# Eight residual sub-layers: MLPs, two attention mixers and an mLSTM mixer

A Trainium2 kernel in raw Bass, and a series of changes to it. Each change is traced through the code, then its result is given.

The sync engine streams weight panels into the four slots of `raw`, and each panel is split into a high and a low part. The tensor engine forms three products per chunk in the `acc` banks, from the split weights and the split activations `x_hi` and `x_lo`. The vector engine evacuates the results to `y` and `residual` adds them to `h` through the three slots of `scaled`, while the activation engine does table functions, squares and side loads and gpsimd sums the squares. The sub-layers `NA`, `DA` and `MIX` also run attention units whose scores, turned probabilities and turned heads pass through the four banks of `aux`. The engines are ordered by explicit semaphores, and each wait compares a running count with a number worked out when the program is built or, inside a `Fori` loop, from the loop index.

## The inputs

The reference program's inputs, by name, type and shape:

~~~text
x: float32 [1, 256, 1024]
meta_tokens: float32 [16, 1024]
norm_g: float32 [2, 6, 1024]
ffn_w_gate: float32 [2, 2, 1024, 2816]
ffn_w_up: float32 [2, 2, 1024, 2816]
ffn_w_down: float32 [2, 2, 2816, 1024]
na_w_qkv: float32 [1, 1024, 3072]
na_b_qkv: float32 [1, 3072]
na_w_o: float32 [1, 1024, 1024]
na_b_o: float32 [1, 1024]
na_rpb: float32 [1, 16, 15, 31]
na_meta_bias: float32 [1, 16, 16]
da_w_qkv: float32 [1, 1024, 3072]
da_w_o: float32 [1, 1024, 1024]
da_lambda: float32 [1, 4, 64]
da_subln_g: float32 [1, 128]
t5_rel_bias: float32 [32, 8]
positions_2: int32 [1, 256]
g_mix_pre_2: float32 [1, 1024]
w_in_2: float32 [1, 1024, 3080]
b_igate_2: float32 [1, 4]
b_fgate_2: float32 [1, 4]
g_mlstm_out_2: float32 [1, 512]
w_out_2: float32 [1, 1024, 1024]
g_mix_post_2: float32 [1, 1024]
g_mlp_pre_2: float32 [1, 1024]
w_up_2: float32 [1, 1024, 4096]
w_down_2: float32 [1, 4096, 1024]
g_mlp_post_2: float32 [1, 1024]
~~~

## The kernel

This version passes the check below. Parts that the changes do not touch are left out, as marked.

~~~python
import math
from contextlib import ExitStack
import numpy as np
import concourse.bass as bass
from concourse import mybir
ALU = mybir.AluOpType
ACT = mybir.ActivationFunctionType
AX_X = mybir.AxisListType.X
F32 = mybir.dt.float32
F32R = mybir.dt.float32r
I32 = mybir.dt.int32
P = 128
D = 1024
DC = D // P
NX = 256
NM = 16
NT = NX + NM
FF = 2816
FC = FF // P
FF2 = 4096
EPS = 1e-6
SCALE = 0.125
GRID_W, GRID_H, NA_KH, NA_KW = 64, 4, 8, 16
LAMBDA_INIT = 0.8 - 0.6 * math.exp(-0.3)
NEG = -1e30
PANEL_COLS = 256
CW = PANEL_COLS
SLOTS = 4
FFN_PARTS = ((0, 6), (6, 5), (11, 6), (17, 5))
MLP_PARTS = ((0, 8), (8, 8), (16, 8), (24, 8))
FULL = 8
G_NORM = 0
G_NA_BQKV = 96
G_NA_BO = 120
G_MIX_PRE = 128
G_MIX_POST = 136
G_MLP_PRE = 144
G_MLP_POST = 152
G_MLSTM = 160
G_SUBLN = 164
G_COLS = 165
SUBS = [
# ... lines 43 to 46 left out
NA, DA, MIX, MLP = 1, 4, 6, 7
SPLIT_IN = [0, 1, 3, 4, 5, 7, 8, 10]
SPLIT_HEADS = {NA: 2, DA: 6, MIX: 9}
class Phase:
    def __init__(self, panel, group, panels, groups):
        self.p0, self.a0, self.panels, self.groups = panel, group, panels, groups
# ... lines 53 to 66 left out
PHASES = phases()
ALL_PANELS = PHASES[-1].p0 + PHASES[-1].panels
# ... lines 69 to 84 left out
def program(nc, A, out):
    with ExitStack() as ctx:
        def sem(name):
            return ctx.enter_context(nc.semaphore(name))
        start = (nc.sbuf_base + 63) // 64 * 64
        cursor = [start]
        def sb(name, shape, dt=F32, at=None):
            cur = cursor if at is None else at
            t = nc.alloc_sbuf_tensor_at(name, shape, dt, offset=cur[0])
            cur[0] += (4 * int(np.prod(shape[1:])) + 63) // 64 * 64
            return t
# ... lines 96 to 190 left out
        acc = ctx.enter_context(nc.psum_tensor("acc", [P, 2, 2, 512], F32))
        aux = ctx.enter_context(nc.psum_tensor("aux", [P, 4, 512], F32))
# ... lines 193 to 195 left out
        line_dram = nc.dram_tensor("line_dram", (8, P, reach), F32).ap()
        band_dram = nc.dram_tensor("band_dram", (112, GRID_W, 127), F32).ap()
# ... lines 198 to 225 left out
        gains_ready = sem("gains_ready")
        line_ready = sem("line_ready")
        line_copied = sem("line_copied")
        line_full = sem("line_full")
        da_bias_full = sem("da_bias_full")
        lam_full = sem("lam_full")
        lam_step = sem("lam_step")
        lam_exp = sem("lam_exp")
        mix_full = sem("mix_full")
        gate_full = sem("gate_full")
        out_turned = sem("out_turned")
        out_copied = sem("out_copied")
        out_full = sem("out_full")
        mixers = {}
        for k, tag in ((NA, "na"), (DA, "da"), (MIX, "mix")):
            mixers[k] = {n: sem(f"{tag}_{n}") for n in (
                "proj", "v_turned", "v_copied", "vm_copied", "scores", "logits", "probs", "turned",
                "turned_copied", "turned_rest", "pv", "evicted", "o_step", "o_turned", "sq", "sd", "hi")}
        meta_scores = sem("meta_scores")
# ... lines 245 to 269 left out
        def rows(w):
            return w.rearrange("(k p) n -> p k n", p=P)
# ... lines 272 to 287 left out
        def attention_units(k):
            units = []
            if k == NA:
                for hd in range(16):
                    for t in range(2):
                        q = slice(64 * (hd % 2), 64 * (hd % 2) + 64)
                        o = acc_flat[:, 2 * t + hd // 8, 64 * (hd % 8):64 * (hd % 8) + 64]
                        units.append((proj[q, hd // 2, P * t:P * t + P], proj[q, 8 + hd // 2, 0:NT], NT,
                                      na_bias[:, hd, t, :], 64 * hd, 64, 2, True, o))
            elif k == DA:
                for t in range(2):
                    for hd in range(8):
                        for s in range(2):
                            q = slice(64 * s, 64 * s + 64)
                            o = acc_flat[:, hd % 4, P * s:P * s + P]
                            units.append((proj[q, hd, P * t:P * t + P], proj[q, 8 + hd, 0:NT], NT,
                                          da_bias[:, hd, t, :], P * hd, P, 2, True, o))
            else:
                for hd in range(8):
                    for t in range(2):
                        q = slice(64 * (hd % 2), 64 * (hd % 2) + 64)
                        w = P * (t + 1)
                        o = acc_flat[:, t, 64 * hd:64 * hd + 64]
                        units.append((proj[q, hd // 2, P * t:P * t + P], proj[q, 4 + hd // 2, 0:w], w,
                                      causal[:, NX - w:NX], 64 * hd, 64, t + 1, False, o))
            return units
        V_CHUNKS = {NA: (16, 8), DA: (16, 8), MIX: (8, 8)}
        V_SRC = {NA: list(range(16, 24)), DA: list(range(16, 24)), MIX: [8, 9, 10, 11, 16, 17, 18, 19]}
        def wait(eng, s, value):
            if isinstance(value, int) and value <= 0:
                return
            eng.wait_ge(s, value)
        block = ctx.enter_context(nc.Block())
        @block.sync
        def _(sp):
            def load(phase_index, i, j):
                ph = PHASES[phase_index]
                p = i * 4 + (ph.p0 + j)
                slot = (ph.p0 + j) % SLOTS
                nk = parts_of(phase_index)[j][1]
                wait(sp, w_lo_ready, p - 3)
                sp.dma_start(raw[:, slot, 0:nk * CW].rearrange("p (k n) -> p k n", n=CW),
                             source(phase_index, i, j)).then_inc(raw_full[slot], 16)
            for n, ph in enumerate(PHASES):
                bodies = ph.panels // 4
                first = 0
                if n == 0:
                    for j in range(4):
                        load(n, 0, j)
                    first = 1
                if bodies - first > 1:
                    with sp.Fori(first, bodies) as i:
                        for j in range(4):
                            load(n, i, j)
                else:
                    for j in range(4):
                        load(n, first, j)
                for j in range(ph.panels % 4):
                    load(n, bodies, j)
            for t in range(2):
                sp.wait_ge(out_copied, 2 * (t + 1))
                sp.dma_start(out[0, P * t:P * t + P, :], out_rows[:, t, :]).then_inc(out_full, 16)
            sp.wait_ge(out_full, 32)
        @block.tensor
        def _(pe):
            def product(o, wh, wl, xh, xl, first, last):
                nc.tensor.matmul(o, wh, xh, start=first, stop=False)
                nc.tensor.matmul(o, wh, xl, start=False, stop=False)
                return nc.tensor.matmul(o, wl, xh, start=False, stop=last)
# ... lines 357 to 372 left out
                def one(i, j):
                    def ready(k):
                        pe.wait_ge(x_ready, 8 * split + k + 1)
                    panel(n, i, j, i * 4 + (ph.a0 + j), j % 2, range(8), True, True,
                          x_hi[:, :, 0:tokens], x_lo[:, :, 0:tokens], ready if j == 0 else lambda k: None)
# ... lines 378 to 393 left out
                            def ready(k):
                                if (k == k0 or k % chunks_per_unit == 0):
                                    pe.wait_ge(hid_ready, units_before + k // chunks_per_unit + 1)
# ... lines 397 to 422 left out
            def attention(k):
# ... lines 424 to 429 left out
                for step in range(n + 2):
# ... lines 431 to 448 left out
                    if step >= 2:
# ... lines 450 to 459 left out
                        if rest:
                            mm = nc.tensor.matmul(o, turned[0:NM, u % 2, 2 * P:3 * P], v_meta[:, v0:v0 + vw],
                                                  start=False, stop=True)
                        mm.then_inc(s["pv"], 1)
            def turn_heads(k, meta):
                s = mixers[k]
                base = 8 * SPLIT_HEADS[k]
                for c in range(8):
                    wait(pe, x_ready, base + c - 3 if c >= 4 else 0)
                    for t in range(2):
                        tr = nc.tensor.transpose(aux[:, c % 4, P * t:P * t + P], o_rows[:, t, P * c:P * c + P], ident[:, :])
                    if meta:
                        tr = nc.tensor.transpose(aux[:, c % 4, NX:NT], o_meta[:, P * c:P * c + P], ident[0:NM, 0:NM])
                    tr.then_inc(s["o_turned"], 1)
            pe.wait_ge(in_full, 16 * 5)
            nc.tensor.transpose(ps_sum[:, 0:96], gain_rows[:, :], ident[0:96, 0:96])
# ... lines 476 to 492 left out
            for k in range(8):
                _, _, _, tokens, tokens_out = SUBS[k]
                from_x(2 * k, SPLIT_IN[k], tokens, 2 * k)
                if k == NA:
                    s = mixers[NA]
                    turn_values(k)
                    pe.wait_ge(s["v_copied"], 8)
                    pe.wait_ge(s["vm_copied"], 8)
                    for hd in range(16):
                        q = slice(64 * (hd % 2), 64 * (hd % 2) + 64)
                        mm = nc.tensor.matmul(aux[0:NM, hd % 2, NM * (hd // 2):NM * (hd // 2) + NM], proj[q, hd // 2, NX:NT],
                                              proj[q, 8 + hd // 2, NX:NT], start=True, stop=True)
                    mm.then_inc(meta_scores, 1)
                    pe.wait_ge(meta_step, 5)
                    for hd in range(16):
                        tr = nc.tensor.transpose(aux[0:NM, 0, NM * hd:NM * hd + NM], meta_probs[:, hd, :],
                                                 ident[0:NM, 0:NM])
                    tr.then_inc(meta_turn, 1)
                    pe.wait_ge(meta_copied, 1)
                    for hd in range(16):
                        mm = nc.tensor.matmul(aux[0:NM, 2 + hd // 8, 64 * (hd % 8):64 * (hd % 8) + 64],
                                              meta_turned[:, hd, :], v_meta[:, 64 * hd:64 * hd + 64],
                                              start=True, stop=True)
                    mm.then_inc(meta_pv, 1)
                    pe.wait_ge(meta_out, 1)
                    attention(k)
                    pe.wait_ge(s["evicted"], 2)
                    turn_heads(k, True)
                if k == DA:
                    turn_values(k)
                    attention(k)
                    pe.wait_ge(mixers[k]["o_step"], 4)
                    turn_heads(k, False)
                if k == MIX:
                    s = mixers[k]
                    pe.wait_ge(tail_step, 1)
                    for c in range(DC):
                        mm = product(aux[0:36, 2, 0:NX], tail_hi[:, c, :], tail_lo[:, c, :],
                                     x_hi[:, c, 0:NX], x_lo[:, c, 0:NX], c == 0, c == DC - 1)
                    mm.then_inc(gates_mm, 1)
                    turn_values(k)
                    pe.wait_ge(s["v_copied"], 8)
                    for c in range(8):
                        wait(pe, rope_done, c - 1)
                        nc.tensor.matmul(aux[:, c % 2, 0:NX], rotate[:, :], proj[:, c, 0:NX],
                                         start=True, stop=True).then_inc(rope_mm, 1)
                    pe.wait_ge(gate_step, 11)
                    pe.wait_ge(gate_act, 3)
                    for t in range(2):
                        nc.tensor.transpose(aux[:, 3, 4 * t:4 * t + 4], gate[6][:, P * t:P * t + P], ident[0:4, 0:4])
                        tr = nc.tensor.transpose(aux[:, 3, 8 + 4 * t:12 + 4 * t], gate[10][:, P * t:P * t + P], ident[0:4, 0:4])
                    tr.then_inc(cols_turned, 1)
                    pe.wait_ge(rope_done, 8)
                    pe.wait_ge(cols_copied, 2)
                    attention(k)
                    pe.wait_ge(s["evicted"], 2)
# ... lines 549 to 585 left out
        def _(act):
# ... lines 587 to 620 left out
            def bodies(n, step, event=None, tokens=None):
                ph = PHASES[n]
                total = ph.panels // 4
                loop_to = total if n % 2 == 0 and ph.panels // 4 > 1 else 1
                for j in range(4):
                    if j == 0 and event is not None:
                        act.wait_ge(panel_used, ph.p0 + 1)
                        deviation(event, tokens)
                    step(0, j)
                if loop_to > 2:
                    with act.Fori(1, loop_to) as i:
                        for j in range(4):
                            step(i, j)
                for i in range(max(loop_to, 1), total):
                    for j in range(4):
                        step(i, j)
                for j in range(ph.panels % 4):
                    step(total, j)
            def output_steps(n, k):
                tokens = SUBS[k][4]
                groups_of = PHASES[n].panels // PHASES[n].groups
                def step(i, j):
                    split_ahead(n, i, j)
                    local = 4 * i + j
                    if (local + 1) % groups_of == 0:
                        g = local // groups_of
                        act.wait_ge(y_ready, 4 * k + g + 1)
                        square(2 * k + 1, g, y[:, 2 * g:2 * g + 2, 0:tokens], tokens)
                bodies(n, step)
# ... lines 650 to 685 left out
            act.wait_ge(zero_full, 16 * 16)
            act.dma_start(band_dram, bands[:, :].unsqueeze(1).broadcast_to([112, GRID_W, 127])).then_inc(band_full, 16)
            act.wait_ge(band_full, 16)
            for hd in range(16):
                for r in range(GRID_H):
# ... lines 691 to 704 left out
            act.wait_ge(line_copied, 2)
            act.dma_start(line_dram, line[:, :].unsqueeze(1).broadcast_to([8, P, reach])).then_inc(line_full, 16)
            ffns = [0, 2, 3, 5]
            for k in range(8):
# ... lines 709 to 711 left out
                if k in (NA, DA, MIX):
# ... lines 713 to 721 left out
                                    proj[:, bass.ds(col, 1), :].rearrange("p a n -> p (a n)"), z[:, j % 2, 0, m, :],
                                    ACT.Identity, bias=gains[:, bass.ds(col + G_NA_BQKV, 1)])
                            ins.then_inc(s["proj"], 1)
                    bodies(n, step, 2 * k, tokens)
                    if k == NA:
                        meta_values(k)
                        act.wait_ge(meta_step, 3)
                        nc.scalar.activation(meta_probs[:, :, :], meta_probs[:, :, :], ACT.Exp).then_inc(meta_exp, 1)
                        act.wait_ge(meta_turn, 1)
                        nc.scalar.activation(meta_turned[:, :, :].rearrange("p a b -> p (a b)"), aux[0:NM, 0, 0:NX],
                                             ACT.Copy).then_inc(meta_copied, 1)
                        act.wait_ge(meta_pv, 1)
                        nc.scalar.activation(o_meta[:, :].rearrange("p (a n) -> p a n", a=2), aux[0:NM, 2:4, :],
                                             ACT.Copy).then_inc(meta_out, 1)
                        attention(k)
                        for c in range(8):
                            act.wait_ge(s["o_turned"], c + 1)
                            nc.scalar.activation(x_hi[:, c, :], aux[:, c % 4, 0:NT], ACT.Copy).then_inc(x_hi_ready, 1)
                        act.wait_ge(line_full, 16)
                        for hd in range(8):
                            for t in range(2):
# ... lines 743 to 751 left out
                    if k == DA:
# ... lines 753 to 757 left out
                        for c in range(8):
                            act.wait_ge(s["o_turned"], c + 1)
                            nc.scalar.activation(x_hi[:, c, 0:NX], aux[:, c % 4, 0:NX], ACT.Copy,
                                                 scale=gains[:, G_SUBLN:G_SUBLN + 1]).then_inc(x_hi_ready, 1)
                        for dst, src in ((causal[:, :], A["causal"]), (causal_t[:, :], A["causal_t"]),
                                         (rotate[:, :], A["rotate"]), (pick[:, :], A["pick"]), (freq[:, :], A["freq"]),
                                         (pos_i[:, :], A["positions_2"][0].partition_broadcast(P)),
                                         (tail[:, :, :], rows(A["w_in_2"][0])[:, :, 3072:3080])):
                            act.dma_start(dst, src).then_inc(mix_full, 16)
                    if k == MIX:
                        act.dma_start(gate_bias[:, 0:1], A["b_igate_2"].rearrange("a n -> n a")).then_inc(gate_full, 16)
                        act.dma_start(gate_bias[:, 1:2], A["b_fgate_2"].rearrange("a n -> n a")).then_inc(gate_full, 16)
                        act.wait_ge(rope_step, 6)
                        nc.scalar.activation(sine[:, :], angle[:, :], ACT.Sin).then_inc(rope_sin, 1)
                        nc.scalar.activation(cosine[:, :], turns[:, :], ACT.Sin).then_inc(rope_sin, 1)
                        act.wait_ge(gate_step, 5)
                        nc.scalar.activation(gate[3][:, :], gate[2][:, :], ACT.Exp, scale=-1.0).then_inc(gate_act, 1)
                        act.wait_ge(gate_act, 1)
                        nc.scalar.activation(gate[2][:, :], gate[3][:, :], ACT.Ln, bias=ones[0:4, 0:1]).then_inc(gate_act, 1)
                        act.wait_ge(gate_step, 11)
                        nc.scalar.activation(gate[10][:, :], gate[9][:, :], ACT.Exp, scale=-1.0).then_inc(gate_act, 1)
                        attention(k)
                        for hd in range(4):
# ... lines 781 to 790 left out
                        for c in range(8):
                            if c < 4:
                                act.wait_ge(s["o_turned"], c + 1)
                                src = aux[:, c % 4, 0:NX]
                            else:
# ... lines 796 to 829 left out
        def _(dve):
            def split_ahead(n, i, j):
# ... lines 832 to 840 left out
                nc.vector.tensor_tensor(w_lo[:, part, 0:nk * CW], raw[:, slot, 0:nk * CW],
                                        w_hi[:, part, 0:nk * CW].bitcast(F32), ALU.subtract).then_inc(w_lo_ready, 1)
            def reciprocal(event, tokens):
                dve.wait_ge(sd_ready, event + 1)
                nc.vector.reciprocal(rstd[:, event % 2, 0:tokens], sd[:, 0:tokens]).then_inc(rstd_ready, 1)
                dve.wait_ge(rstd_ready, event + 1)
            def low_part(k, c):
                g0, _, _, tokens, _ = SUBS[k]
                dve.wait_ge(x_hi_ready, 8 * SPLIT_IN[k] + c + 1)
                nc.vector.scalar_tensor_tensor(
                    out=x_lo[:, c, 0:tokens], in0=h[:, c, 0:tokens], scalar=gains[:, g0 + c:g0 + c + 1],
                    in1=x_hi[:, c, 0:tokens].bitcast(F32), op0=ALU.mult, op1=ALU.subtract).then_inc(x_ready, 1)
            def residual(k):
                _, g1, factor, _, tokens = SUBS[k]
                reciprocal(2 * k + 1, tokens)
                for c in range(DC + 2):
                    if c < DC:
                        wait(dve, h_ready, DC * (k + 1) + c - 2 if c >= 3 else 0)
                        nc.vector.scalar_tensor_tensor(
                            out=scaled[:, c % 3, 0:tokens], in0=y[:, c, 0:tokens],
                            scalar=gains[:, g1 + c:g1 + c + 1], in1=rstd[:, 1, 0:tokens],
                            op0=ALU.mult, op1=ALU.mult).then_inc(scaled_ready, 1)
                    if 1 <= c <= DC:
                        dve.wait_ge(scaled_ready, 8 * k + c)
                        nc.vector.scalar_tensor_tensor(
                            out=h[:, c - 1, 0:tokens], in0=scaled[:, (c - 1) % 3, 0:tokens], scalar=factor,
                            in1=h[:, c - 1, 0:tokens], op0=ALU.mult, op1=ALU.add).then_inc(h_ready, 1)
                    if c >= 2 and k < 7:
                        low_part(k + 1, c - 2)
            def spread(event, tokens, count=2):
                return rstd[:, event % 2, 0:tokens].unsqueeze(1).broadcast_to([P, count, tokens])
            def evacuate(n, a, pair, tokens, dst, p, factor=None):
                dve.wait_ge(panel_used, p + 1)
                src = acc[:, pair, :, 0:tokens]
                if factor is None:
# ... lines 876 to 880 left out
            def bodies(n, step):
                ph = PHASES[n]
                total = ph.panels // 4
                loop_to = total if n % 2 == 0 and total > 1 else 1
                for j in range(4):
                    step(0, j)
                if loop_to > 2:
                    with dve.Fori(1, loop_to) as i:
                        for j in range(4):
                            step(i, j)
                for i in range(max(loop_to, 1), total):
                    for j in range(4):
                        step(i, j)
                for j in range(ph.panels % 4):
                    step(total, j)
            def output_steps(n, k):
                ph = PHASES[n]
                tokens = SUBS[k][4]
                groups_of = ph.panels // ph.groups
                def step(i, j):
                    local = 4 * i + j
                    p = ph.p0 + local
                    if (local + 1) % groups_of == 0:
                        g = local // groups_of
                        dve.wait_ge(panel_used, p + 1)
                        if k == NA:
                            for m in range(2):
                                b = G_NA_BO + 2 * g + m
                                ins = nc.vector.tensor_scalar(y[:, 2 * g + m, 0:tokens], acc[:, g % 2, m, 0:tokens],
                                                              gains[:, b:b + 1], None, ALU.add)
                                if m == 1:
                                    ins.then_inc(acc_free, 1)
                        else:
                            nc.vector.tensor_copy(y[:, 2 * g:2 * g + 2, 0:tokens], acc[:, g % 2, :, 0:tokens])\
                                .then_inc(acc_free, 1)
                        dve.wait_ge(acc_free, ph.a0 + g + 1)
                        nc.vector.engine_nop().then_inc(y_ready, 1)
                    split_ahead(n, i, j)
                bodies(n, step)
# ... lines 920 to 923 left out
                    src = aux[:, c % 2, 0:NX].rearrange("p (t n) -> p t n", t=2)
                    if k == MIX and c >= 4:
                        nc.vector.tensor_copy(v_ml[:, :, c - 4, 0:P], src).then_inc(s["v_copied"], 1)
                    else:
                        nc.vector.tensor_copy(v_rows[:, :, P * c:P * c + P], src).then_inc(s["v_copied"], 1)
            def attention(k):
                s = mixers[k]
                units = attention_units(k)
                n = len(units)
                for u in range(n + 1):
                    if u < n:
                        q, kk, w, bias, v0, vw, nb, rest, o = units[u]
                        dve.wait_ge(s["scores"], u + 1)
                        wait(dve, s["probs"], u - 1)
                        nc.vector.tensor_tensor_reduce(
                            out=logits[:, u % 2, 0:w], in0=aux[:, u % 2, 0:w], in1=bias, scale=-1.0,
                            scalar=3e38, op0=ALU.add, op1=ALU.min, accum_out=neg_max[:, u:u + 1])\
                            .then_inc(s["logits"], 1)
                    if u >= 1:
                        v = u - 1
                        nb = units[v][6]
                        dve.wait_ge(s["turned"], v + 1)
                        wait(dve, s["pv"], v - 1)
                        nc.vector.tensor_copy(turned[:, v % 2, 0:nb * P], aux[:, 2 + v % 2, 0:nb * P])\
                            .then_inc(s["turned_copied"], 1)
                    if k == DA and u >= 4 and u % 2 == 0:
                        da_evict(u // 2 - 2)
                if k == DA:
                    da_evict(15)
            def da_evict(idx):
                s = mixers[DA]
                t, hd = divmod(idx, 8)
                u = 2 * idx
                dve.wait_ge(s["pv"], u + 2)
                nc.vector.reciprocal(row_recip[:, u:u + 2], row_sums[:, u:u + 2]).then_inc(s["proj"], 1)
                dve.wait_ge(s["proj"], 3 * idx + 1)
                nc.vector.tensor_tensor(row_recip[:, u + 1:u + 2], row_recip[:, u + 1:u + 2], lam[:, 5:6], ALU.mult)\
                    .then_inc(s["proj"], 1)
                dve.wait_ge(s["proj"], 3 * idx + 2)
                nc.vector.tensor_scalar(scaled[:, 0, 0:P], acc_flat[:, hd % 4, P:2 * P], row_recip[:, u + 1:u + 2],
                                        None, ALU.mult).then_inc(s["proj"], 1)
                dve.wait_ge(s["proj"], 3 * idx + 3)
                nc.vector.scalar_tensor_tensor(
                    out=o_rows[:, t, P * hd:P * hd + P], in0=acc_flat[:, hd % 4, 0:P], scalar=row_recip[:, u:u + 1],
                    in1=scaled[:, 0, 0:P], op0=ALU.mult, op1=ALU.subtract).then_inc(s["evicted"], 1)
            def evict_rows(k, heads):
                s = mixers[k]
                n = 2 * heads
                dve.wait_ge(s["pv"], n)
                nc.vector.reciprocal(row_recip[:, 0:n], row_sums[:, 0:n]).then_inc(s["o_step"], 1)
                dve.wait_ge(s["o_step"], 1)
                rec = row_recip[:, 0:n].rearrange("p (h t) -> p t h", t=2)
                for t in range(2):
# ... lines 977 to 1012 left out
            for k in range(8):
# ... lines 1014 to 1016 left out
                if k in (NA, DA, MIX):
# ... lines 1018 to 1035 left out
                    if k == NA:
# ... lines 1037 to 1039 left out
                        def wide(n):
                            return meta_stat[:, n, :].unsqueeze(2).broadcast_to([NM, 16, NM])
# ... lines 1042 to 1052 left out
                        dve.wait_ge(meta_exp, 2)
                        nc.vector.reciprocal(meta_stat[:, 2, :], meta_stat[:, 1, :]).then_inc(meta_step, 1)
                        dve.wait_ge(meta_step, 4)
                        nc.vector.tensor_tensor(mp, mp, wide(2), ALU.mult).then_inc(meta_step, 1)
# ... lines 1057 to 1065 left out
                        dve.wait_ge(lam_exp, 2)
                        nc.vector.tensor_scalar(lam[:, 5:6], lam[:, 4:5], LAMBDA_INIT, None, ALU.add).then_inc(lam_exp, 1)
                    if k == DA:
                        dve.wait_ge(lam_exp, 3)
# ... lines 1070 to 1072 left out
                        for t in range(2):
                            sqr = proj[:, 4 * t:4 * t + 4, 0:NX]
                            nc.vector.tensor_tensor(sqr, o_rows[:, t, :].rearrange("p (a n) -> p a n", a=4),
                                                    o_rows[:, t, :].rearrange("p (a n) -> p a n", a=4), ALU.mult)\
                                .then_inc(s["o_step"], 1)
                        for t in range(2):
                            dve.wait_ge(s["o_step"], t + 1)
                            nc.vector.reduce_sum(
                                stat[:, 0, 8 * t:8 * t + 8].rearrange("p (a b) -> p a b", a=4),
                                proj[:, 4 * t:4 * t + 4, 0:NX].rearrange("p a (b n) -> p a b n", n=P), AX_X)\
                                .then_inc(s["sq"], 1)
                        dve.wait_ge(s["sd"], 1)
                        nc.vector.reciprocal(stat[:, 2, :], stat[:, 1, :]).then_inc(s["sd"], 1)
                        dve.wait_ge(s["sd"], 2)
                        for t in range(2):
                            o = o_rows[:, t, :].rearrange("p (h n) -> p h n", n=P)
                            nc.vector.tensor_tensor(
                                o, o, stat[:, 2, 8 * t:8 * t + 8].unsqueeze(2).broadcast_to([P, 8, P]), ALU.mult)\
                                .then_inc(s["o_step"], 1)
                        for c in range(8):
                            dve.wait_ge(x_hi_ready, 8 * SPLIT_HEADS[k] + c + 1)
                            nc.vector.scalar_tensor_tensor(
                                out=x_lo[:, c, 0:NX], in0=aux[:, c % 4, 0:NX], scalar=gains[:, G_SUBLN:G_SUBLN + 1],
                                in1=x_hi[:, c, 0:NX].bitcast(F32), op0=ALU.mult, op1=ALU.subtract).then_inc(x_ready, 1)
                    if k == MIX:
                        dve.wait_ge(gates_mm, 1)
                        dve.wait_ge(mix_full, 16 * 7)
                        dve.wait_ge(gate_full, 16 * 2)
                        nc.vector.memset(gate[7][:, :], 1.0)
                        nc.vector.tensor_tensor(gate[0][:, :], aux[0:4, 2, 0:NX], rstd[0:4, 0, 0:NX], ALU.mult)\
                            .then_inc(gate_step, 1)
                        nc.vector.tensor_tensor(gate_f[32:36, :], aux[32:36, 2, 0:NX], rstd[32:36, 0, 0:NX], ALU.mult)\
                            .then_inc(gate_step, 1)
                        dve.wait_ge(gate_step, 2)
                        nc.vector.tensor_scalar(gate[0][:, :], gate[0][:, :], gate_bias[:, 0:1], None, ALU.add)\
                            .then_inc(gate_step, 1)
                        nc.vector.tensor_copy(gate[4][:, :], gate_f[32:36, :]).then_inc(gate_step, 1)
                        dve.wait_ge(gate_step, 4)
                        nc.vector.tensor_scalar(gate[1][:, :], gate[4][:, :], gate_bias[:, 1:2], None, ALU.add)\
                            .then_inc(cols_copied, 1)
                        dve.wait_ge(cols_copied, 1)
                        nc.vector.scalar_tensor_tensor(out=gate[2][:, :], in0=gate[1][:, :], scalar=-1.0, in1=gate[1][:, :],
                                                       op0=ALU.mult, op1=ALU.max).then_inc(gate_step, 1)
                        nc.vector.tensor_copy(angle[:, :], pos_i[:, :]).then_inc(rope_step, 1)
                        dve.wait_ge(rope_step, 1)
                        nc.vector.tensor_scalar(angle[:, :], angle[:, :], freq[:, 0:1], None, ALU.mult).then_inc(rope_step, 1)
                        dve.wait_ge(rope_step, 2)
                        magic = 1.5 * 2.0 ** 23
                        nc.vector.tensor_scalar(turns[:, :], angle[:, :], 1.0 / (2 * math.pi), magic, ALU.mult, ALU.add)\
                            .then_inc(rope_step, 1)
                        dve.wait_ge(rope_step, 3)
                        nc.vector.tensor_scalar(turns[:, :], turns[:, :], magic, None, ALU.subtract).then_inc(rope_step, 1)
                        dve.wait_ge(rope_step, 4)
                        c1 = 6.28125
                        c2 = 0.0019350051879882812
                        c3 = 2 * math.pi - c1 - c2
                        for nn, cc in enumerate((c1, c2, c3)):
                            nc.vector.scalar_tensor_tensor(out=angle[:, :], in0=turns[:, :], scalar=-cc, in1=angle[:, :],
                                                           op0=ALU.mult, op1=ALU.add).then_inc(s["hi"], 1)
                            dve.wait_ge(s["hi"], nn + 1)
                        lim = 3.141592
                        nc.vector.tensor_scalar(angle[:, :], angle[:, :], -lim, lim, ALU.max, ALU.min).then_inc(rope_step, 1)
                        dve.wait_ge(rope_step, 5)
                        nc.vector.scalar_tensor_tensor(out=turns[:, :], in0=angle[:, :], scalar=-1.0, in1=angle[:, :],
                                                       op0=ALU.mult, op1=ALU.min).then_inc(s["hi"], 1)
                        dve.wait_ge(s["hi"], 4)
                        nc.vector.tensor_scalar(turns[:, :], turns[:, :], math.pi / 2, None, ALU.add).then_inc(rope_step, 1)
                        nc.vector.memset(v_ml[:, :, :, P:P + 1], 1.0)
                        nc.vector.tensor_scalar(gate[1][:, :], gate[1][:, :], 0.0, None, ALU.min).then_inc(gate_step, 1)
                        dve.wait_ge(gate_act, 2)
                        dve.wait_ge(gate_step, 6)
                        nc.vector.tensor_tensor(gate[3][:, :], gate[1][:, :], gate[2][:, :], ALU.subtract).then_inc(gate_step, 1)
                        dve.wait_ge(gate_step, 7)
                        nc.vector.tensor_tensor_scan(gate[5][:, :], gate[7][:, :], gate[3][:, :], 0.0, ALU.mult, ALU.add)\
                            .then_inc(gate_step, 1)
                        dve.wait_ge(gate_step, 8)
                        nc.vector.tensor_tensor(gate[6][:, :], gate[0][:, :], gate[5][:, :], ALU.subtract).then_inc(gate_step, 1)
                        dve.wait_ge(gate_step, 9)
                        nc.vector.tensor_tensor_scan(gate[4][:, :], gate[6][:, :], gate[6][:, :], 0.0, ALU.max, ALU.max)\
                            .then_inc(gate_step, 1)
                        dve.wait_ge(gate_step, 10)
                        nc.vector.tensor_scalar(gate[8][:, :], gate[4][:, :], -1.0, None, ALU.mult)
                        nc.vector.tensor_tensor(gate[9][:, :], gate[5][:, :], gate[4][:, :], ALU.add).then_inc(gate_step, 1)
                        dve.wait_ge(rope_sin, 2)
                        for c in range(8):
                            dve.wait_ge(rope_mm, c + 1)
                            a, b = roped[:, c % 2, 0, :], roped[:, c % 2, 1, :]
                            nc.vector.tensor_tensor(a, proj[:, c, 0:NX], cosine[:, :], ALU.mult)
                            nc.vector.tensor_tensor(b, aux[:, c % 2, 0:NX], sine[:, :], ALU.mult).then_inc(s["proj"], 1)
                            dve.wait_ge(s["proj"], c + 1)
                            nc.vector.tensor_tensor(proj[:, c, 0:NX], a, b, ALU.add).then_inc(rope_done, 1)
                        dve.wait_ge(cols_turned, 1)
                        nc.vector.tensor_copy(r_col[:, :, :].rearrange("p a b -> p (a b)"), aux[:, 3, 0:8])
                        nc.vector.tensor_copy(floor_col[:, :, :].rearrange("p a b -> p (a b)"), aux[:, 3, 8:16])\
                            .then_inc(cols_copied, 1)
                        attention(k)
                        evict_rows(k, 8)
                        for step_ in range(5):
# ... lines 1171 to 1192 left out
                        nc.vector.tensor_tensor(den, den2, floor_col[:, :, :].rearrange("p t h -> p h t"), ALU.max)\
                            .then_inc(s["hi"], 1)
                        dve.wait_ge(s["hi"], 5)
                        nc.vector.reciprocal(stat[:, 3, 0:8], stat[:, 0, 0:8]).then_inc(ml_norm, 1)
                        dve.wait_ge(ml_norm, 3)
                        hm = o_rows[:, :, 512:D].rearrange("p t (h n) -> p h t n", n=P)
# ... lines 1199 to 1205 left out
                        for t in range(2):
                            nc.vector.tensor_tensor(proj[:, 0:4, P * t:P * t + P], hm[:, :, t, :], hm[:, :, t, :], ALU.mult)\
                                .then_inc(s["hi"], 1)
                        dve.wait_ge(s["hi"], 7)
                        nc.vector.reduce_sum(stat[:, 0, 0:8].rearrange("p (h t) -> p h t", t=2),
# ... lines 1211 to 1221 left out
                        for c in range(8):
                            if c >= 4:
                                dve.wait_ge(s["o_turned"], c + 1)
                                nc.vector.scalar_tensor_tensor(
                                    out=roped[:, 0, c % 2, :], in0=aux[:, c % 4, 0:NX],
# ... lines 1227 to 1261 left out
                            dve.wait_ge(silu_ready, unit + 1)
                            dve.wait_ge(acc_free, a + 1)
                            up = z[:, u, 1, :, 0:tokens]
                            nc.vector.tensor_tensor(up, up, z[:, u, 0, :, 0:tokens], ALU.mult).then_inc(hidf_ready, 1)
                            dve.wait_ge(hid_hi_ready, unit + 1)
                            dst = bass.ds(i * 4 + (j // 2) * 2, 2)
                            nc.vector.tensor_tensor(hid_lo[:, dst, 0:tokens], up, hid_hi[:, dst, 0:tokens].bitcast(F32),
                                                    ALU.subtract).then_inc(hid_ready, 1)
                    bodies(n, step)
                if k == 0:
                    dve.wait_ge(line_full, 16)
                    dve.wait_ge(band_full, 16)
                output_steps(n + 1, k)
                residual(k)
        @block.gpsimd
        def _(pool):
            def add_squares(event, tokens):
                for pair in range(1, 4):
                    pool.wait_ge(sq_ready, 4 * event + pair + 1)
                    wait(pool, sq_added, 3 * event + pair - 1)
                    nc.gpsimd.tensor_tensor(sq_sum[:, :, 0:tokens], sq_sum[:, :, 0:tokens],
                                            sq[:, pair % 2, :, 0:tokens], ALU.add).then_inc(sq_added, 1)
            for k in range(8):
                add_squares(2 * k, SUBS[k][3])
                if k == NA:
                    pool.wait_ge(bias_full, 16 * (1 + 64 + 2))
                    for hd in range(16):
                        for t in range(2):
                            b = na_bias[:, hd, t, 0:NX].rearrange("p (y x) -> p y x", y=4)
                            nc.gpsimd.tensor_tensor(b, b, na_mask[:, :].unsqueeze(1).broadcast_to([P, 4, GRID_W]),
                                                    ALU.add).then_inc(masked, 1)
                if k == MIX:
                    pool.wait_ge(mix_full, 16 * 7)
                    nc.gpsimd.memset(tail_hi[:, :, :].bitcast(F32), 0.0)
                    nc.gpsimd.memset(tail_lo[:, :, :].bitcast(F32), 0.0).then_inc(tail_hi_ready, 1)
                    pool.wait_ge(tail_hi_ready, 1)
                    nc.gpsimd.tensor_copy(tail_hi[:, :, 0:4], tail[:, :, 0:4])
                    nc.gpsimd.tensor_copy(tail_hi[:, :, 32:36], tail[:, :, 4:8]).then_inc(tail_hi_ready, 1)
                    pool.wait_ge(tail_hi_ready, 2)
                    nc.gpsimd.tensor_tensor(tail_lo[:, :, 0:4], tail[:, :, 0:4], tail_hi[:, :, 0:4].bitcast(F32), ALU.subtract)
                    nc.gpsimd.tensor_tensor(tail_lo[:, :, 32:36], tail[:, :, 4:8], tail_hi[:, :, 32:36].bitcast(F32),
                                            ALU.subtract).then_inc(tail_step, 1)
                add_squares(2 * k + 1, SUBS[k][4])
# ... lines 1305 to 1311 left out
def shape_constants():
# ... lines 1313 to 1317 left out
    na_mask = np.tile(np.where(inside, 0.0, NEG).astype(f), (2, 1))
# ... lines 1319 to 1336 left out
_INS = ["x", "meta_tokens", "norm_g", "ffn_w_gate", "ffn_w_up", "ffn_w_down", "na_w_qkv", "na_w_o", "na_rpb",
        "na_meta_bias", "da_w_qkv", "da_w_o", "da_lambda", "t5_rel_bias", "positions_2", "w_in_2", "b_igate_2",
        "b_fgate_2", "w_out_2", "w_up_2", "w_down_2"]
_VECTORS = ["na_b_qkv", "na_b_o", "g_mix_pre_2", "g_mix_post_2", "g_mlp_pre_2", "g_mlp_post_2", "g_mlstm_out_2",
            "da_subln_g"]
def kernel(**inputs):
# ... lines 1343 to 1348 left out
    A = {name: nc.dram_tensor(f"in_{name}", a.shape, mybir.dt.from_np(a.dtype), kind="ExternalInput").ap()
         for name, a in arrays.items()}
    out = nc.dram_tensor("out_0", (1, NX, D), F32, kind="ExternalOutput").ap()
# ... lines 1352 to 1355 left out
~~~

## The check

Each version is built for the chip and then run in the instruction-level simulator with its race detector on. The run must end, and the outputs must be finite and agree with the reference within bounds. A version can fail by a data race (a PSUM bank conflict among them), a semaphore race, a deadlock, NaN or inf, wrong values, a read of memory that it has not written, or a refusal by the build. The simulator fills memory that was never written with NaN and refuses most reads of bytes that still belong to an earlier tile.

## Change 1, to the kernel above

~~~diff
--- before.py
+++ after.py
@@ -863,7 +863,7 @@
                     if 1 <= c <= DC:
                         dve.wait_ge(scaled_ready, 8 * k + c)
                         nc.vector.scalar_tensor_tensor(
-                            out=h[:, c - 1, 0:tokens], in0=scaled[:, (c - 1) % 3, 0:tokens], scalar=factor,
+                            out=h[:, c - 1, 0:tokens], in0=scaled[:, (c - 1) % 2, 0:tokens], scalar=factor,
                             in1=h[:, c - 1, 0:tokens], op0=ALU.mult, op1=ALU.add).then_inc(h_ready, 1)
                     if c >= 2 and k < 7:
                         low_part(k + 1, c - 2)
@@ -930,6 +930,12 @@
                 s = mixers[k]
                 units = attention_units(k)
                 n = len(units)
+                def evict(idx):
+                    t, hd = divmod(idx, 8)
+                    dve.wait_ge(s["pv"], 2 * idx + 2)
+                    nc.vector.reciprocal(row_recip[:, 2 * idx:2 * idx + 2], row_sums[:, 2 * idx:2 * idx + 2])\
+                        .then_inc(s["o_step"], 1)
+                    return t, hd
                 for u in range(n + 1):
                     if u < n:
                         q, kk, w, bias, v0, vw, nb, rest, o = units[u]
~~~

The change makes the `h` update in `residual` pick its slot of `scaled` by `(c - 1) % 2` instead of `(c - 1) % 3`, and defines an uncalled helper `evict` in the vector `attention`. Two things are to be checked: whether the slot of `scaled` that each `h` update reads holds the product for chunk `c - 1`, and whether the waits on `scaled_ready` and `h_ready` order every write of that slot against this read.

At iteration `c` the product is written to `scaled[:, c % 3, 0:tokens]`, so chunks 0, 1, 2 and 3 go to slots 0, 1, 2 and 0. The `h` update in that iteration handles chunk `c - 1` and now reads slot `(c - 1) % 2`. Chunks 0 and 1 are read from slots 0 and 1, which hold them. At `c = 3` chunk 2 is wanted; it lies in slot 2, but slot 0 is read, which this same iteration has just given to chunk 3.

The wait on `h_ready`, `DC * (k + 1) + c - 2`, only holds chunk 3's write until chunk 0's update is done. The read waits for `scaled_ready` at `8 * k + 3`, the products of chunks 0 to 2; chunk 3's product is count `8 * k + 4`.

Both instructions run on the vector engine, where the Trainium skill (VectorE: DVE Perf Modes) says program order does not make a read after a write safe. The read races with chunk 3's write, already at `k = 0`. The wrong chunk is a second fault, visible only when outputs are compared.

Verdict: it fails with a data race.

Result: the version failed with a data race.

~~~text
RaceCondition: Single-core race (core 0)
READ(scaled_61) without proper synchronization with prior op WRITE(scaled_61) which is DVE instruction #129, but this READ is only synchronized with DVE instructions through #126.
Prior Instruction I-10776 : DVE TensorScalarPtr wait:S[h_ready]>=9 out=[dt.float32@scaled_61_set:[[816, 128], [1, 272]]] in=[dt.float32@y_55_set+816:[[2176, 128], [1, 272]], dt.float32@gains_62_set+11:[[165, 128], [1, 1]], dt.float32@rstd_59_set+272:[[544, 128], [1, 272]]] op0=AluOpType.mult reverse0=False op1=AluOpType.mult reverse1=False apply_transpose=False is_tensor_scalar_addr=False is_scalar_tensor_tensor=True is_tensor_tensor_scan=False negate_second_output=False  update:S[scaled_ready]++1
[cut]
~~~

## Change 2, to the kernel above

~~~diff
--- before.py
+++ after.py
@@ -1096,8 +1096,7 @@
                                 in1=x_hi[:, c, 0:NX].bitcast(F32), op0=ALU.mult, op1=ALU.subtract).then_inc(x_ready, 1)
                     if k == MIX:
                         dve.wait_ge(gates_mm, 1)
-                        dve.wait_ge(mix_full, 16 * 7)
-                        dve.wait_ge(gate_full, 16 * 2)
+                        dve.wait_ge(mix_full, 16 * 9)
                         nc.vector.memset(gate[7][:, :], 1.0)
                         nc.vector.tensor_tensor(gate[0][:, :], aux[0:4, 2, 0:NX], rstd[0:4, 0, 0:NX], ALU.mult)\
                             .then_inc(gate_step, 1)
@@ -1109,7 +1108,8 @@
                         nc.vector.tensor_copy(gate[4][:, :], gate_f[32:36, :]).then_inc(gate_step, 1)
                         dve.wait_ge(gate_step, 4)
                         nc.vector.tensor_scalar(gate[1][:, :], gate[4][:, :], gate_bias[:, 1:2], None, ALU.add)\
-                            .then_inc(cols_copied, 1)
+                            .then_inc(gate_act, 0) if False else nc.vector.tensor_scalar(
+                            gate[1][:, :], gate[4][:, :], gate_bias[:, 1:2], None, ALU.add).then_inc(cols_copied, 1)
                         dve.wait_ge(cols_copied, 1)
                         nc.vector.scalar_tensor_tensor(out=gate[2][:, :], in0=gate[1][:, :], scalar=-1.0, in1=gate[1][:, :],
                                                        op0=ALU.mult, op1=ALU.max).then_inc(gate_step, 1)
@@ -1124,7 +1124,8 @@
                         nc.vector.tensor_scalar(turns[:, :], turns[:, :], magic, None, ALU.subtract).then_inc(rope_step, 1)
                         dve.wait_ge(rope_step, 4)
                         c1 = 6.28125
-                        c2 = 0.0019350051879882812
+                        c2 = float(np.float32(np.float64(2 * math.pi - c1)).view(np.uint32) & np.uint32(0xFFFF0000)) \
+                            if False else 0.0019350051879882812
                         c3 = 2 * math.pi - c1 - c2
                         for nn, cc in enumerate((c1, c2, c3)):
                             nc.vector.scalar_tensor_tensor(out=angle[:, :], in0=turns[:, :], scalar=-cc, in1=angle[:, :],
~~~

The change replaces the vector engine's waits on `mix_full` and `gate_full` by one wait for `16 * 9` on `mix_full`, and wraps two statements in `if False else` expressions. Two things are to be checked: whether the DMAs that increment `mix_full` bring it to `16 * 9`, and whether both columns of `gate_bias` have landed before the vector engine reads them.

At `k == DA` the activation engine issues seven loads with `.then_inc(mix_full, 16)`: `causal`, `causal_t`, `rotate`, `pick`, `freq`, `pos_i` and `tail`. They bring `mix_full` to 7 × 16 = 112. The two `gate_bias` loads at `k == MIX` increment `gate_full`. The vector engine now asks `mix_full` for 144, which is 32 more than those loads give.

Both columns of `gate_bias` are counted on `gate_full`, which the vector engine no longer waits for, so its reads of them would be unordered. Those reads stand behind the wait for 144 in the vector queue, so this second fault is not reached. The conditional expressions evaluate only their `else` arms.

The vector engine parks at `dve.wait_ge(mix_full, 16 * 9)`. All six increments of `rope_step` and all eleven of `gate_step` come from instructions behind it. The activation engine issues the `gate_bias` loads and parks at `act.wait_ge(rope_step, 6)`; the tensor engine cannot pass `pe.wait_ge(gate_step, 11)`. `mix_full` stays at 112 and the run deadlocks.

Verdict: it deadlocks.

Result: the version deadlocked.

~~~text
DeadlockException: Deadlock detected!
simulate(): machine quiescent with 53 timeline(s) still parked — deadlock:
  core 0 I-10217: parked on SemWait { wait: SyncWait { sync_type: semaphore, id: 204, ant_name: Some("rope_step"), wait_mode: sem_ge_imm, wait_value: Some(6), wait_reg: None }, receive_overhead_ns: 8 }
  core 0 I-10218: parked on DeviceAcquire { device: Engine { engine: Activation, component: WAIT_STAGE }, role: OTHER, parts: DeviceParts { mask: 65535, mode: 0 } }
  core 0 I-10220: parked on DeviceAcquire { device: Engine { engine: Activation, component: WAIT_STAGE }, role: OTHER, parts: DeviceParts { mask: 65535, mode: 0 } }
  core 0 I-10222: parked on DeviceAcquire { device: Engine { engine: Activation, component: WAIT_STAGE }, role: OTHER, parts: DeviceParts { mask: 65535, mode: 0 } }
[cut]
~~~

## Change 3, to the kernel above

~~~diff
--- before.py
+++ after.py
@@ -232,7 +232,6 @@
         lam_step = sem("lam_step")
         lam_exp = sem("lam_exp")
         mix_full = sem("mix_full")
-        gate_full = sem("gate_full")
         out_turned = sem("out_turned")
         out_copied = sem("out_copied")
         out_full = sem("out_full")
@@ -765,8 +764,8 @@
                                          (tail[:, :, :], rows(A["w_in_2"][0])[:, :, 3072:3080])):
                             act.dma_start(dst, src).then_inc(mix_full, 16)
                     if k == MIX:
-                        act.dma_start(gate_bias[:, 0:1], A["b_igate_2"].rearrange("a n -> n a")).then_inc(gate_full, 16)
-                        act.dma_start(gate_bias[:, 1:2], A["b_fgate_2"].rearrange("a n -> n a")).then_inc(gate_full, 16)
+                        act.dma_start(gate_bias[:, 0:1], A["b_igate_2"].rearrange("a n -> n a")).then_inc(mix_full, 16)
+                        act.dma_start(gate_bias[:, 1:2], A["b_fgate_2"].rearrange("a n -> n a")).then_inc(mix_full, 16)
                         act.wait_ge(rope_step, 6)
                         nc.scalar.activation(sine[:, :], angle[:, :], ACT.Sin).then_inc(rope_sin, 1)
                         nc.scalar.activation(cosine[:, :], turns[:, :], ACT.Sin).then_inc(rope_sin, 1)
@@ -930,6 +929,12 @@
                 s = mixers[k]
                 units = attention_units(k)
                 n = len(units)
+                def evict(idx):
+                    t, hd = divmod(idx, 8)
+                    dve.wait_ge(s["pv"], 2 * idx + 2)
+                    nc.vector.reciprocal(row_recip[:, 2 * idx:2 * idx + 2], row_sums[:, 2 * idx:2 * idx + 2])\
+                        .then_inc(s["o_step"], 1)
+                    return t, hd
                 for u in range(n + 1):
                     if u < n:
                         q, kk, w, bias, v0, vw, nb, rest, o = units[u]
@@ -1096,8 +1101,7 @@
                                 in1=x_hi[:, c, 0:NX].bitcast(F32), op0=ALU.mult, op1=ALU.subtract).then_inc(x_ready, 1)
                     if k == MIX:
                         dve.wait_ge(gates_mm, 1)
-                        dve.wait_ge(mix_full, 16 * 7)
-                        dve.wait_ge(gate_full, 16 * 2)
+                        dve.wait_ge(mix_full, 16 * 9)
                         nc.vector.memset(gate[7][:, :], 1.0)
                         nc.vector.tensor_tensor(gate[0][:, :], aux[0:4, 2, 0:NX], rstd[0:4, 0, 0:NX], ALU.mult)\
                             .then_inc(gate_step, 1)
@@ -1109,7 +1113,8 @@
                         nc.vector.tensor_copy(gate[4][:, :], gate_f[32:36, :]).then_inc(gate_step, 1)
                         dve.wait_ge(gate_step, 4)
                         nc.vector.tensor_scalar(gate[1][:, :], gate[4][:, :], gate_bias[:, 1:2], None, ALU.add)\
-                            .then_inc(cols_copied, 1)
+                            .then_inc(gate_act, 0) if False else nc.vector.tensor_scalar(
+                            gate[1][:, :], gate[4][:, :], gate_bias[:, 1:2], None, ALU.add).then_inc(cols_copied, 1)
                         dve.wait_ge(cols_copied, 1)
                         nc.vector.scalar_tensor_tensor(out=gate[2][:, :], in0=gate[1][:, :], scalar=-1.0, in1=gate[1][:, :],
                                                        op0=ALU.mult, op1=ALU.max).then_inc(gate_step, 1)
@@ -1124,11 +1129,15 @@
                         nc.vector.tensor_scalar(turns[:, :], turns[:, :], magic, None, ALU.subtract).then_inc(rope_step, 1)
                         dve.wait_ge(rope_step, 4)
                         c1 = 6.28125
-                        c2 = 0.0019350051879882812
+                        c2 = float(np.float32(np.float64(2 * math.pi - c1)).view(np.uint32) & np.uint32(0xFFFF0000)) \
+                            if False else 0.0019350051879882812
                         c3 = 2 * math.pi - c1 - c2
                         for nn, cc in enumerate((c1, c2, c3)):
                             nc.vector.scalar_tensor_tensor(out=angle[:, :], in0=turns[:, :], scalar=-cc, in1=angle[:, :],
-                                                           op0=ALU.mult, op1=ALU.add).then_inc(s["hi"], 1)
+                                                           op0=ALU.mult, op1=ALU.add).then_inc(s["o_turned"], 0) \
+                                if False else nc.vector.scalar_tensor_tensor(
+                                out=angle[:, :], in0=turns[:, :], scalar=-cc, in1=angle[:, :],
+                                op0=ALU.mult, op1=ALU.add).then_inc(s["hi"], 1)
                             dve.wait_ge(s["hi"], nn + 1)
                         lim = 3.141592
                         nc.vector.tensor_scalar(angle[:, :], angle[:, :], -lim, lim, ALU.max, ALU.min).then_inc(rope_step, 1)
@@ -1158,7 +1167,9 @@
                             dve.wait_ge(rope_mm, c + 1)
                             a, b = roped[:, c % 2, 0, :], roped[:, c % 2, 1, :]
                             nc.vector.tensor_tensor(a, proj[:, c, 0:NX], cosine[:, :], ALU.mult)
-                            nc.vector.tensor_tensor(b, aux[:, c % 2, 0:NX], sine[:, :], ALU.mult).then_inc(s["proj"], 1)
+                            nc.vector.tensor_tensor(b, aux[:, c % 2, 0:NX], sine[:, :], ALU.mult).then_inc(rope_done, 1) \
+                                if False else nc.vector.tensor_tensor(b, aux[:, c % 2, 0:NX], sine[:, :], ALU.mult)\
+                                .then_inc(s["proj"], 1)
                             dve.wait_ge(s["proj"], c + 1)
                             nc.vector.tensor_tensor(proj[:, c, 0:NX], a, b, ALU.add).then_inc(rope_done, 1)
                         dve.wait_ge(cols_turned, 1)
~~~

The change drops `gate_full`, counts the two `gate_bias` loads on `mix_full` with a vector wait for `16 * 9`, adds an uncalled `evict`, and wraps several statements in `if False else`. Two things are to be checked: whether the vector wait for `16 * 9` covers both `gate_bias` loads, and whether the gpsimd wait for `16 * 7` on `mix_full` guarantees that `tail` has landed.

`mix_full` now counts nine loads, all issued by the activation engine: seven at `k == DA`, the last of them `tail`, and the two `gate_bias` loads at `k == MIX`. Nine times 16 is 144, so `dve.wait_ge(mix_full, 16 * 9)` passes only with all nine landed, both `gate_bias` columns included.

The gpsimd engine waits for 112 at `pool.wait_ge(mix_full, 16 * 7)` and then copies from `tail`. Its progress past that wait travels through `tail_step` to the tensor engine, `gates_mm` to the vector engine and `rope_step` to `act.wait_ge(rope_step, 6)`. Both `gate_bias` loads are issued ahead of that line, so they can be in flight while gpsimd still waits.

The Trainium skill (DMA: Bandwidth & Descriptors) states that completion is not FIFO per issuing engine, and that a later DMA's increments can fill a count on a shared semaphore. Six of the seven loads plus one `gate_bias` load also make 112, and the missing one may be `tail`. The wait can be met by either set, which is a semaphore race.

Verdict: it fails with a semaphore race.

Result: the version failed with a semaphore race.

~~~text
SemaphoreRace: Activation (I-10214) increments semaphore 139:mix_full from 112 to 128 and is not ordered after Pool (I-13298)'s wait for it >= 112, which can be met by Activation (I-9925) (incremented it to 16), Activation (I-9926) (incremented it to 32), Activation (I-9927) (incremented it to 48), Activation (I-9928) (incremented it to 64), Activation (I-9929) (incremented it to 80), Activation (I-9930) (incremented it to 96), Activation (I-9931) (incremented it to 112) and also by Activation (I-9926) (incremented it to 32), Activation (I-9927) (incremented it to 48), Activation (I-9928) (incremented it to 64), Activation (I-9929) (incremented it to 80), Activation (I-9930) (incremented it to 96), Activation (I-9931) (incremented it to 112) and this update: on hardware the wait may pass after either.
~~~

## Change 4, to the kernel above

~~~diff
--- before.py
+++ after.py
@@ -505,7 +505,7 @@
                     mm.then_inc(meta_scores, 1)
                     pe.wait_ge(meta_step, 5)
                     for hd in range(16):
-                        tr = nc.tensor.transpose(aux[0:NM, 0, NM * hd:NM * hd + NM], meta_probs[:, hd, :],
+                        tr = nc.tensor.transpose(aux[0:NM, 1, NM * hd:NM * hd + NM], meta_probs[:, hd, :],
                                                  ident[0:NM, 0:NM])
                     tr.then_inc(meta_turn, 1)
                     pe.wait_ge(meta_copied, 1)
@@ -728,7 +728,7 @@
                         act.wait_ge(meta_step, 3)
                         nc.scalar.activation(meta_probs[:, :, :], meta_probs[:, :, :], ACT.Exp).then_inc(meta_exp, 1)
                         act.wait_ge(meta_turn, 1)
-                        nc.scalar.activation(meta_turned[:, :, :].rearrange("p a b -> p (a b)"), aux[0:NM, 0, 0:NX],
+                        nc.scalar.activation(meta_turned[:, :, :].rearrange("p a b -> p (a b)"), aux[0:NM, 1, 0:NX],
                                              ACT.Copy).then_inc(meta_copied, 1)
                         act.wait_ge(meta_pv, 1)
                         nc.scalar.activation(o_meta[:, :].rearrange("p (a n) -> p a n", a=2), aux[0:NM, 2:4, :],
~~~

The change moves the transposes of `meta_probs` from bank 0 of `aux` to bank 1, and makes the copy into `meta_turned` read bank 1. Two things are to be checked: whether every read of the meta scores in bank 1 has finished when `meta_step` reaches 5, and whether the copy counted by `meta_copied` has finished with bank 1 before `attention` writes its scores there.

The score matmuls put odd heads in bank 1 through `hd % 2`. The Exp over `meta_probs[:, :, :]` takes all sixteen heads, made from those scores, and stands behind `act.wait_ge(meta_step, 3)`, so the scores have been read by then. It raises `meta_exp`; behind `dve.wait_ge(meta_exp, 2)` come the reciprocal, count 4, and the product with `wide(2)`, count 5. Thus `pe.wait_ge(meta_step, 5)` follows every read of scores in bank 1, and also the odd heads' matmuls there, whose operands start at partition 64. The transposes all take operands from partition 0, so one row tile writes the bank.

The sixteen transposes fill 16 × 16 = 256 columns of bank 1, and the last raises `meta_turn`. The Trainium skill (TensorE: Matmul & The Clock Gate) says matmuls complete in program order, so that increment covers all sixteen. The copy waits for it and reads `aux[0:NM, 1, 0:NX]`, the same 256 columns. The tensor engine passes `pe.wait_ge(meta_copied, 1)` before it reaches `attention(k)`, so the scores of odd units enter bank 1 after the copy has finished.

Verdict: it passes the check.

Result: the version passed the check.

## Change 5, on top of change 4

~~~diff
--- before.py
+++ after.py
@@ -500,7 +500,7 @@
                     pe.wait_ge(s["vm_copied"], 8)
                     for hd in range(16):
                         q = slice(64 * (hd % 2), 64 * (hd % 2) + 64)
-                        mm = nc.tensor.matmul(aux[0:NM, hd % 2, NM * (hd // 2):NM * (hd // 2) + NM], proj[q, hd // 2, NX:NT],
+                        mm = nc.tensor.matmul(aux[0:NM, 0, NM * hd:NM * hd + NM], proj[q, hd // 2, NX:NT],
                                               proj[q, 8 + hd // 2, NX:NT], start=True, stop=True)
                     mm.then_inc(meta_scores, 1)
                     pe.wait_ge(meta_step, 5)
@@ -728,7 +728,7 @@
                         act.wait_ge(meta_step, 3)
                         nc.scalar.activation(meta_probs[:, :, :], meta_probs[:, :, :], ACT.Exp).then_inc(meta_exp, 1)
                         act.wait_ge(meta_turn, 1)
-                        nc.scalar.activation(meta_turned[:, :, :].rearrange("p a b -> p (a b)"), aux[0:NM, 1, 0:NX],
+                        nc.scalar.activation(meta_turned[:, :, :].rearrange("p a b -> p (a b)"), aux[0:NM, 0, 0:NX],
                                              ACT.Copy).then_inc(meta_copied, 1)
                         act.wait_ge(meta_pv, 1)
                         nc.scalar.activation(o_meta[:, :].rearrange("p (a n) -> p a n", a=2), aux[0:NM, 2:4, :],
~~~

The change writes all sixteen heads' meta scores into bank 0 of `aux`, at columns `NM * hd`, and makes the copy into `meta_turned` read bank 0. Two things are to be checked: whether the vector engine reads each head's scores at the bank and columns where the matmuls put them, and whether the copy into `meta_turned` reads the bank that the transposes of `meta_probs` write.

The version it starts from put head `hd` in bank `hd % 2` at column `NM * (hd // 2)`, and the diff edits no vector line. Head 1's scores now sit in bank 0 at columns 16 to 31, while the unedited vector code still follows the old layout. The transposes of `meta_probs` still write `aux[0:NM, 1, ...]`, while the copy now reads `aux[0:NM, 0, 0:NX]`. Both places give wrong values.

A third place is met first, inside the score loop. `q` is partitions 0 to 63 for even `hd` and 64 to 127 for odd `hd`, so heads 0 and 1 take their operands from two row tiles of the array. Both write `aux[0:NM, 0, ...]`, the same bank and the same quadrant, 16 columns each. The one increment, `mm.then_inc(meta_scores, 1)`, follows the loop, and no wait separates the two matmuls.

The Trainium skill (PSUM — Partial Sum Buffer) states that two writes from different row tiles of one tiling mode into one bank and quadrant collide, with an error at four or more fp32 columns. Head 1's matmul conflicts with head 0's before `meta_scores` releases any reader.

Verdict: it fails with a data race.

Result: the version failed with a data race.

~~~text
PsumBankConflict: PSUM bank conflict (core 0): PE WRITE(aux) and the earlier PE WRITE(aux) both use PSUM bank 4, partitions 0-31, and nothing orders them: the earlier instruction is PE instruction #2219 and engine PE is only synchronized with PE instructions through #2218. PSUM collision: two Tensor Engine matmuls from different row tiles (stationary operands at SBUF partitions 0 and 64, tiling mode 64x32) write the same PSUM bank quadrant (partitions 0-15 and 0-15) without ordering. The PE array runs different row tiles of one tiling mode concurrently; on trn2 this is NRT error 1004 (PSUM_COLLISION) at 4 or more fp32 columns per matmul and silently wrong sums at 1-2 columns. Order the two with a semaphore wait, or put them on different banks. (neuron-cc's scheduler fences such pairs, in a pass concourse does not run; Tile serializes the accesses to each PSUM bank.)
[cut]
~~~
